# A change to a kernel

A Trainium2 kernel in raw Bass. Each change is traced through the code before it is run; then its result is given, and at the end why.

## The inputs

From the reference program:

~~~python
D_MODEL = 1024
BATCH = 1
SEQ = 1024
DEPTH = 1
D_MIX = D_MODEL
SB_HEAD_DIM = 64
D_SB = D_MIX // 2
SB_HEADS = D_SB // SB_HEAD_DIM
BLOCK_Q = 128
D_LRU = D_MIX // 4
LRU_BLOCKS = 4
LRU_BLOCK = D_LRU // LRU_BLOCKS
LRU_CONV_WIDTH = 4
LRU_C = 8.0
D_CONF = D_MIX // 4
CONF_CONV_WIDTH = 31
D_IN = 3 * D_SB + 2 * D_LRU + 2 * D_CONF
N_GROUPS = 4
EXPERTS_PER_GROUP = 8
N_EXPERTS = N_GROUPS * EXPERTS_PER_GROUP
TOP_K_FINE = 2
D_EXPERT = D_MODEL // 2
MOE_BLOCK = 256
EPS = 1e-6
DEPTH_2 = 2
GRID_W = 64
CTX_LEN = 256
DEEPNORM_ALPHA = (2 * DEPTH_2) ** 0.25
DEEPNORM_BETA = (8 * DEPTH_2) ** -0.25
LN_EPS = 1e-6
N_EVEN = (DEPTH_2 + 1) // 2
N_ODD = DEPTH_2 // 2
GLA_HEADS = 4
GLA_DK = 64
GLA_DV = 128
GLA_QK_W = GLA_HEADS * GLA_DK
GLA_V_W = GLA_HEADS * GLA_DV
GLA_GATE_RANK = 16
GLA_TAU = 16.0
GLA_CHUNK = 64
MLA_HEADS = 8
MLA_NOPE = 64
MLA_ROPE = 32
MLA_V = 64
MLA_Q_RANK = 256
MLA_KV_RANK = 128
MLA_V_W = MLA_HEADS * MLA_V
MLA_SCALE = (MLA_NOPE + MLA_ROPE) ** -0.5
def setup_inputs(seed=0):
    out = dict(first_inputs(seed))
    for name, value in second_inputs(seed + 1).items():
        if name != "x":
            out[name + "_2"] = value
    return out
def setup_inputs(seed=0):
    import zlib
    import numpy as np
    out = dict(_drawn_inputs(seed))
    spreads = {}
    factors = {'k_norm_g': 2.785,
     'lru_ba': 8.0,
     'lru_bx': 6.201,
     'conf_ln_b': 4.255,
     'conf_pw_b': 2.903,
     'ctx_2': 8.0,
     'c_ctx_2': 4.153,
     'ada_b_2': 5.148,
     'gla_b_2': 8.0,
     'gla_norm_g_2': 8.0,
     'mla_q_norm_g_2': 8.0,
     'mla_w_uq_2': 6.905,
     'mla_kv_norm_g_2': 8.0,
     'sgu_b_2': 4.841}
    for name, (base, spread) in spreads.items():
        noise = np.random.default_rng([zlib.crc32(name.encode()), seed]).standard_normal(out[name].shape)
        drawn = base * np.exp(spread * noise) if base else spread * noise
        out[name] = jnp.asarray(drawn.astype(out[name].dtype))
    for name, factor in factors.items():
        out[name] = (out[name] * factor).astype(out[name].dtype)
    return out
~~~

## The kernel

This version passes the check below. Parts that the changes do not touch are left out, as marked.

~~~python
from contextlib import ExitStack
import concourse.bass as bass
from concourse import mybir
F32 = mybir.dt.float32
F32R = mybir.dt.float32r
I32 = mybir.dt.int32
U32 = mybir.dt.uint32
ALU = mybir.AluOpType
ACT = mybir.ActivationFunctionType
AX = mybir.AxisListType.X
ADD, SUB, MUL, MAX, MIN = ALU.add, ALU.subtract, ALU.mult, ALU.max, ALU.min
EPS = 1e-6
# ... lines 13 to 16 left out
    def up(self, *key):
        self.n += self.step
        assert not Signal.settled or self.count[key] == self.n, (self.sem, key)
        self.count[key] = self.n
        return self.sem, self.step
    def at(self, *key):
        return self.sem, self.count[key] if Signal.settled else self.count.get(key, 0)
# ... lines 24 to 26 left out
    def up(self, *key):
        return self.base.up(self.stage, *key)
    def at(self, *key):
        return self.base.at(self.stage, *key)
# ... lines 31 to 42 left out
    def wait_ge(self, sem, value):
        if value > self.had.get(id(sem), 0):
            self.had[id(sem)] = value
            self.e.wait_ge(sem, value)
    def then(self, ins, sig, *key):
        ins.then_inc(*sig.up(*key))
        self.wait_ge(*sig.at(*key))
class Ring:
    def __init__(self, banks):
        self.banks, self.bank, self.before, self.empty = banks, {}, {}, {}
        self.start()
    def start(self):
        self.at, self.held = {}, {}
    def take(self, key, order):
        n = self.at.get(order, 0)
        self.at[order] = n + 1
        return self.take_bank(key, order[n % len(order)])
    def take_bank(self, key, b):
        self.bank[key] = b
        self.before[key] = self.held.get(b)
        self.held[b] = key
        return self.banks[b]
    def ps(self, *key):
        return self.banks[self.bank[key]]
    def emptied(self, *key):
        return self.empty.get(self.before[key], [])
    def frees(self, key, *counts):
        self.empty[key] = list(counts)
# ... lines 71 to 73 left out
T = 1024
NT = 8
D = 1024
# ... lines 77 to 90 left out
    same = (s // 64) == (t // 64)
# ... lines 92 to 122 left out
def build(nc, A, out):
    constants_at = {}
    at = 0
# ... lines 126 to 132 left out
    with ctx:
        MEM = ctx.enter_context(nc.sbuf_tensor("mem", [128, 401 * K4 // 2], F32))
        mem_at = nc.sbuf_base - 401 * K4 * 2
        CS = ctx.enter_context(nc.sbuf_tensor("cst", [128, NC - 256], F32))
        SM = ctx.enter_context(nc.sbuf_tensor("small", [128, 552], F32))
        PSM = ctx.enter_context(nc.psum_tensor("psm", [128, 8, 512], F32))
        PB = Ring([PSM[:, i, :] for i in range(8)])
# ... lines 140 to 146 left out
        def mem(kb, shape, p=128):
            n = 1
            for s in shape:
                n *= s
            o = round(kb * K4)
            ap = MEM[0:p, o:o + n]
            if len(shape) == 2:
                ap = ap.rearrange("p (a b) -> p a b", a=shape[0])
            if len(shape) == 3:
                ap = ap.rearrange("p (a b c) -> p a b c", a=shape[0], b=shape[1])
            return ap
# ... lines 158 to 163 left out
        def cst(name):
            o, n = constants_at[name]
            return CS[:, o:o + n]
# ... lines 167 to 172 left out
        def mm(p, o, l, r, start, stop):
            return p.e.matmul(o, l, r, start=start, stop=stop, skip_group_check=True)
# ... lines 175 to 179 left out
        def take(p, *key, order=ALL):
            ps = PB.take(key, order)
            for count in PB.emptied(*key):
                p.wait_ge(*count)
            return ps
        def take_bank(p, b, *key):
            ps = PB.take_bank(key, b)
            for count in PB.emptied(*key):
                p.wait_ge(*count)
            return ps
# ... lines 190 to 196 left out
        def rsqrt(p, o, src, n, s, *key):
            p.then(p.e.activation(o, src, ACT.Ln, scale=1.0 / n, bias=epsc[0:o.shape[0], 0:1]), s, "ln", *key)
            return p.e.activation(o, o, ACT.Exp, scale=-0.5)
        X = mem(0, [NT, D])
# ... lines 201 to 242 left out
            def frees(self, i, count):
                self.free[i] = count
# ... lines 245 to 263 left out
        slot_in = {kb: load(f"slot{kb}_in") for kb in (64, 72, 80, 88, 96, 104, 112, 128, 144, 147, 160)}
        def piece(kb, src, col, n=256):
# ... lines 266 to 276 left out
        mv = small(16)
        mvv = mv.rearrange("p (t k) -> p t k", k=2)
        rs8 = small(8)
        nb8 = small(8)
        sq8 = small(8)
        def bn_row(p, s, i, src, arrived=None):
# ... lines 283 to 287 left out
            p.e.bn_aggr(mvv[:, i, :], b).then_inc(*s.up("mv", i))
        class Turned:
# ... lines 290 to 310 left out
            def mean_square_vector(self, p, q=None):
                a, b = self.part(q)[0], self.part(q)[-1] + 1
                p.wait_ge(*self.dve.at("mv", b - 1))
                if not self.center:
                    p.then(p.e.tensor_tensor(sq8[:, a:b], mvv[:, a:b, 0], mvv[:, a:b, 0], MUL), self.dve, "sq", q)
                    p.e.tensor_tensor(sq8[:, a:b], sq8[:, a:b], mvv[:, a:b, 1], ADD).then_inc(*self.dve.up("ms", q))
            def stats_scalar(self, p, q=None):
                a, b = self.part(q)[0], self.part(q)[-1] + 1
                if not self.center:
                    p.wait_ge(*self.dve.at("ms", q))
                    src = sq8[:, a:b]
                else:
                    p.wait_ge(*self.dve.at("mv", b - 1))
                    src = mvv[:, a:b, 1]
                rsqrt(p, rs8[:, a:b], src, 1, self.act, "rs", q).then_inc(*self.act.up("rs", q))
            def center_vector(self, p, q=None):
                a, b = self.part(q)[0], self.part(q)[-1] + 1
                p.wait_ge(*self.act.at("rs", q))
                p.e.scalar_tensor_tensor(nb8[:, a:b], mvv[:, a:b, 0], -1.0, rs8[:, a:b], MUL, MUL).then_inc(*self.dve.up("nb", q))
            def norm_vector(self, p, q=None):
                if self.center:
                    p.wait_ge(*self.dve.at("nb", q))
                p.wait_ge(*self.act.at("rs", q))
# ... lines 334 to 340 left out
            def norm_scalar(self, p, q=None):
                if self.center:
                    p.wait_ge(*self.dve.at("nb", q))
                p.wait_ge(*self.act.at("rs", q))
# ... lines 345 to 402 left out
        XRP = mem(160, [2, 1027])
# ... lines 404 to 549 left out
        def qk_tail_tensor(p, k):
            ps = take(p, "qs", k, order=SB_ if k < 14 else LB_)
            p.wait_ge(*in_act.at("sq", k))
            mm(p, ps[:, :], cst("bd64"), sqb[k % 4], True, True).then_inc(*in_pe.up("qs", k))
        SPLIT_AT = {1: 5, 5: 6, 9: 7, 13: 8, 14: 9}
        def project_scalar(p, lru, conf):
# ... lines 556 to 578 left out
            for k, (e, half) in enumerate(QKT):
# ... lines 580 to 582 left out
                p.e.activation(sqb[k % 4], PB.ps("qk", k), ACT.Square).then_inc(*in_act.up("sq", k))
# ... lines 584 to 600 left out
        def qk_tail_scalar(p, k):
# ... lines 602 to 604 left out
            rsqrt(p, rb[k % 2], PB.ps("qs", k), 64, in_act, "r", k).then_inc(*in_act.up("r", k))
# ... lines 606 to 673 left out
        def lru_scalar(p):
# ... lines 675 to 680 left out
            for j in range(2):
                LT = XRP[:, j, 0:1024]
# ... lines 683 to 709 left out
                p.e.activation(LT, LT, ACT.Exp, scale=0.5).then_inc(*lru_act.up("root", j))
                for _ in range(4):
                    yield
        def lru_vector(p):
# ... lines 714 to 729 left out
            for j in range(2):
                LT = XRP[:, j, 0:1024]
                for _ in range(5):
                    yield
                for half in range(2):
                    s0 = slice(512 * half, 512 * half + 512)
                    p.wait_ge(*lru_act.at("2t", j, half))
                    p.e.tensor_tensor(LT[:, s0], LT[:, s0], LTM, SUB).then_inc(*lru_dve.up("one", j, half))
# ... lines 738 to 752 left out
        def conf_tensor(p):
# ... lines 754 to 760 left out
            for half in range(2):
                p.wait_ge(*conf_act.at("sq", half, 1))
# ... lines 763 to 765 left out
                s0 = slice(512 * half, 512 * half + 512)
                p.wait_ge(*conf_dve.at("silu", half, 1))
                p.wait_ge(*pw_in.at())
                for j in range(2):
                    cb = take(p, "cw", half, j, order=AZ)
                    mm(p, cb[:, :], pw[:, 0, 128 * j:128 * j + 128], CA[:, 0, s0], True, False)
                    mm(p, cb[:, :], pw[:, 1, 128 * j:128 * j + 128], CA[:, 1, s0], False, True).then_inc(*conf_pe.up("pw", half, j))
# ... lines 773 to 775 left out
        def conf_scalar(p):
            for _ in range(62):
                yield
            for half in range(2):
                s0 = slice(512 * half, 512 * half + 512)
                for j in range(2):
# ... lines 782 to 784 left out
                    p.e.activation(CQ[:, j, :], CA[:, j, s0], ACT.Square).then_inc(*conf_act.up("sq", half, j))
# ... lines 786 to 790 left out
                rsqrt(p, CR, PB.ps("cs", half), 256, conf_act, "r", half).then_inc(*conf_act.up("r", half))
                PB.frees(("cs", half), conf_act.at("ln", "r", half))
                for j in range(2):
                    p.wait_ge(*conf_dve.at("ln", half, j))
                    p.e.activation(CQ[:, j, :], CA[:, j, s0], ACT.Sigmoid).then_inc(*conf_act.up("e", half, j))
# ... lines 796 to 804 left out
        def conf_vector(p):
# ... lines 806 to 818 left out
            for half in range(2):
                s0 = slice(512 * half, 512 * half + 512)
# ... lines 821 to 826 left out
            for half in range(2):
                s0 = slice(512 * half, 512 * half + 512)
# ... lines 829 to 833 left out
                for j in range(2):
                    p.wait_ge(*conf_act.at("e", half, j))
                    p.e.tensor_tensor(CA[:, j, s0], CA[:, j, s0], CQ[:, j, :], MUL).then_inc(*conf_dve.up("silu", half, j))
# ... lines 837 to 858 left out
        wo_act, wo_dve, wo_pe = [Later(x, "wo") for x in (at_act, at_dve, at_pe)]
        def attention_sync(p):
# ... lines 861 to 864 left out
            for i in range(NT):
                if i == 6:
                    p.wait_ge(*wo_dve.at(1))
                p.e.dma_start(X[:, i, :], xs[:, i, :]).then_inc(*x_in[i].up("again"))
# ... lines 869 to 898 left out
                        out_sums_tensor(p, 0, t, take_bank(p, (7, 0)[t], "on", 0, t))
        def keys_tensor(p, s):
            hp, qt = ITEMS[s]
            n = 128 * qt + 128
            for c in range(1 + qt // 4):
# ... lines 904 to 907 left out
                for h in range(2):
                    q0 = 64 * h
# ... lines 910 to 957 left out
        def attention_scalar(p, conf):
# ... lines 959 to 961 left out
            p.e.activation(STEP[:, 383:384], cst("ident")[:, 127:128], ACT.Copy).then_inc(*at_act.up("step"))
# ... lines 963 to 1026 left out
        def left_vector(p, s):
# ... lines 1028 to 1031 left out
            for h in range(2):
                keep = KP[s % 3][:, h, 0:n][:, ::-1]
                p.e.tensor_tensor_scan(keep, keep, zero.broadcast_to([128, n]), 1.0, MUL, ADD).then_inc(*at_dve.up("left", s, h))
# ... lines 1035 to 1048 left out
        NSQ = [mem(kb, [512]) for kb in (TB, TB + 2, TB + 4, TB + 6, 144, 146, 148, 150)]
        NR = [mem(kb, [512]) for kb in (152, 154, 156, 158, 152, 154)]
        YH = [rounded(48 + 4 * j, 1024) for j in range(8)]
# ... lines 1052 to 1057 stand in the diff
        def out_sums_tensor(p, half, t, ps):
            j0, j1 = GROUPS[t]
            for j in range(j0, j1):
                p.wait_ge(*on_act.at("sq", half, j))
                last = mm(p, ps[:, :], cst("ones"), NSQ[j], j == j0, j == j1 - 1)
            last.then_inc(*on_pe.up("sum", half, t))
        def attention_read(p):
            p.wait_ge(*at_pe.at("pv", N_AT // 2 - 1))
        def out_squares_scalar(p, half, t):
            j0, j1 = GROUPS[t]
            if half:
                p.wait_ge(*on_pe.at("sum", 0, t))
            for j in range(j0, j1):
                p.e.activation(NSQ[j], yt(j)[:, 512 * half:512 * half + 512], ACT.Square).then_inc(*on_act.up("sq", half, j))
# ... lines 1072 to 1077 left out
        def out_rsqrt(p, half, t):
            j0, j1 = GROUPS[t]
            p.wait_ge(*on_pe.at("sum", half, t))
            rsqrt(p, NR[3 * half + t], PB.ps("on", half, t), 128 * (j1 - j0), on_act, half, t).then_inc(*on_act.up("r", half, t))
# ... lines 1082 to 1089 left out
        def out_lo_vector(p, half, t):
            s0 = slice(512 * half, 512 * half + 512)
            j0, j1 = GROUPS[t]
            for j in range(j0, j1):
                p.wait_ge(*on_act.at("hi", half, j))
                p.e.tensor_tensor(YL[j][:, s0], yt(j)[:, s0], YH[j][:, s0].bitcast(F32), SUB).then_inc(*on_dve.up("lo", half, j))
        def w_out_part(p, i, q, js, ps, first, end):
            for j in js:
                last = mm3(p, ps[:, :], Y2, WO2_, j, slice(128 * i, 128 * i + 128), slice(512 * q, 512 * q + 512),
                           first and j == js[0], end and j == js[-1])
            if end:
                last.then_inc(*wo_pe.up(i, q))
        def w_out_tensor(p):
            own, mixed = (4, 5, 6, 7), (0, 1, 2, 3)
            p.wait_ge(*wo_dve.at(7))
            for i in range(3):
                for q in range(2):
                    ps = take(p, "wo", i, q)
                    for j in own:
                        p.wait_ge(*on_dve.at("lo", 0, j))
                        w_out_part(p, i, q, (j,), ps, j == own[0], False)
                    if i == 0 and q == 0:
                        out_sums_tensor(p, 0, 2, take(p, "on", 0, 2))
            p.wait_ge(*wo_dve.at(3))
            p.wait_ge(*on_dve.at("lo", 0, 3))
            for i in range(3):
                for q in range(2):
                    w_out_part(p, i, q, mixed, PB.ps("wo", i, q), False, True)
                if i == 0:
                    for t in range(3):
                        out_sums_tensor(p, 1, t, take(p, "on", 1, t))
# ... lines 1121 to 1127 stand in the diff
                out_hi_scalar(p, 0, t)
            p.wait_ge(*at_dve.at("y", N_AT // 2 - 1))
            out_squares_scalar(p, 0, 2)
# ... lines 1131 to 1141 left out
        def w_out_vector(p):
# ... lines 1143 to 1151 left out
            for i in range(NT):
                p.wait_ge(*x_in[i].at("again"))
                for q in range(2):
                    s_ = slice(512 * q, 512 * q + 512)
                    p.wait_ge(*wo_pe.at(i, q))
                    p.e.tensor_tensor(X[:, i, s_], PB.ps("wo", i, q), X[:, i, s_], ADD).then_inc(*wo_dve.up("x", i, q))
                    PB.frees(("wo", i, q), wo_dve.at("x", i, q))
                if i == 0:
                    for t in range(3):
                        out_rows_vector(p, 1, t)
                    for t in range(3):
# ... lines 1163 to 1175 stand in the diff
            p.e.dma_start(cnd[:, 0:8], A["c_2"][0].rearrange("(p c) -> p c", c=8)).then_inc(*cond_in.up("c"))
            p.e.dma_start(cnd[:, 8:16], A["c_ctx_2"].rearrange("(p c) -> p c", c=8)).then_inc(*cond_in.up("all"))
            p.wait_ge(*on_pe.at("sum", 1, 2))
            p.e.memset(SCP, 0.0).then_inc(*ada_pool_.up("zero"))
        def ada_silu(p):
            p.wait_ge(*cond_in.at("all"))
# ... lines 1182 to 1195 stand in the diff
                    if a < b:
                        p.e.dma_start(dst[:, a - n0:b - n0],
                                      A["ada_w_2"][l].rearrange("(p c) n -> p c n", c=8)[:, 2 * k + h, a - 3072 * l:b - 3072 * l]
                                      ).then_inc(*ada_slot(i).up("ada", i, h, l))
# ... lines 1200 to 1210 stand in the diff
                ada_fetch(p, i)
        def ada_tensor(p, i0, i1):
            for i in range(i0, i1):
                g, k = i // 4, i % 4
                ps = take_bank(p, 5 + g, "ada", g) if k == 0 else PB.ps("ada", g)
                if k == 0:
                    p.wait_ge(*ada_act.at("silu"))
# ... lines 1218 to 1224 stand in the diff
                        last = mm(p, ps[32 * j:32 * j + 32, :], SCP[:, 2 * k + h, :], mem(ADA_AT[i][h], [2048])[:, 512 * j:512 * j + 512],
                                  False, k == 3 and h == 1)
# ... lines 1227 to 1232 stand in the diff
                n = 4 * g + j
# ... lines 1234 to 1310 stand in the diff
            for s in shape:
                n *= s
# ... lines 1313 to 1316 left out
        L = tmp(8, 36)
        LC, LF = L[:, :, 0:4], L[:, :, 4:36]
        i4 = cst("iota")[:, 0:4].unsqueeze(1).broadcast_to([128, 8, 4])
        i32_ = cst("iota")[:, 0:32].unsqueeze(1).broadcast_to([128, 8, 32])
# ... lines 1321 to 1338 left out
        def onehot(p, o, i, v, n, iota, idx, *key):
            p.then(p.e.tensor_tensor(o, i, bcast(v, n), ALU.is_equal), rt_dve, "eq", *key)
            p.then(p.e.tensor_scalar(o, o, -64.0, 64.0, MUL, ADD), rt_dve, "far", *key)
            p.then(p.e.tensor_tensor(o, o, iota, ADD), rt_dve, "at", *key)
            p.then(p.e.tensor_reduce(idx, o, AX, MIN), rt_dve, "first", *key)
# ... lines 1344 to 1347 left out
            p.then(p.e.tensor_scalar(o, o, 12582912.0, None, SUB), rt_dve, "whole", *key)
        def router_vector(p):
# ... lines 1350 to 1356 stand in the diff
            p.then(e.tensor_reduce(mc, LC, AX, MAX), rt_dve, "mc")
            e.tensor_tensor(ec, LC, bcast(mc, 4), SUB).then_inc(*rt_dve.up("ec"))
# ... lines 1359 to 1362 left out
            p.then(e.tensor_copy(mask.rearrange("p a (g e) -> p a g e", g=4), oc.unsqueeze(3).broadcast_to([128, 8, 4, 8])),
# ... lines 1364 to 1400 left out
            p.then(e.scalar_tensor_tensor(OV, PO, -float(CAP), CAPS.unsqueeze(1).broadcast_to([128, 8, 32]), ADD, ALU.is_ge), rt_dve, "over")
            p.then(e.tensor_tensor(OV, OV, BO.unsqueeze(1).broadcast_to([128, 8, 32]), MUL), rt_dve, "moved")
            p.then(e.tensor_tensor(PO, PO, OV, ADD), rt_dve, "slot")
            p.then(e.scalar_tensor_tensor(PO, RANK.unsqueeze(1).broadcast_to([128, 8, 32]), 128.0, PO, MUL, ADD), rt_dve, "place")
            for k, o in enumerate((o1, o2)):
                p.then(e.tensor_tensor(OV, PO, o, MUL), rt_dve, "of", k)
# ... lines 1407 to 1410 left out
            p.then(e.tensor_tensor(RH, cst("iota")[:, 0:NBLK].unsqueeze(1).broadcast_to([128, 16, NBLK]),
                                   BLK.unsqueeze(2).broadcast_to([128, 16, NBLK]), ALU.is_equal), rt_dve, "in block")
            e.tensor_tensor(RH, RH, cst("row").unsqueeze(2).broadcast_to([128, 16, NBLK]), MUL).then_inc(*rt_dve.up("row in block"))
            p.wait_ge(*rt_dve.at("slot in block"))
            for i in range(4):
                s_ = slice(4 * i, 4 * i + 4)
                e.tensor_tensor(SL[:, s_, :], cst("iota").unsqueeze(1).broadcast_to([128, 4, 128]),
                                SLOT[:, s_].unsqueeze(2).broadcast_to([128, 4, 128]), ALU.is_equal).then_inc(*rt_dve.up("in slot", i))
            io15 = cst("iota")[:, 0:15].unsqueeze(2).broadcast_to([128, 15, 32])
            p.then(e.tensor_tensor(EB, NVI.unsqueeze(1).broadcast_to([128, 15, 32]), io15, ALU.is_le), rt_dve, "eb")
# ... lines 1421 to 1442 left out
            p.then(e.tensor_reduce(SPARE, RIVAL, AX, ADD), rt_dve, "order")
# ... lines 1444 to 1448 left out
            p.then(p.e.scalar_tensor_tensor(ROW, ps, -1.0, ROW, ADD, ADD), rt_dve, "row")
# ... lines 1450 to 1462 left out
        def router_tensor(p):
            ps = take(p, "pos", order=FEW)
# ... lines 1465 to 1468 left out
            ps = take(p, "tot", order=FEW)
            p.wait_ge(*rt_dve.at("tot"))
            mm(p, ps[:, 0:32], cst("ones"), TOT, True, True).then_inc(*rt_pe.up("tot"))
        def table_tensor(p):
            ps = take(p, "tab", order=FEW)
# ... lines 1474 to 1478 left out
        def rows_pool(p):
            p.wait_ge(*n2_dve.at("h", 7))
# ... lines 1481 to 1500 left out
        for n, (nm, c, w) in turns:
            if n < NMB:
                for q in range(2):
                    for m, rank in enumerate(BLOCKS[n]):
# ... lines 1505 to 1509 left out
        WE = Pieces("experts", pieces, slot_in)
# ... lines 1511 to 1520 left out
        y_out = [load("y0_out"), load("y1_out")]
        moe_pe, moe_act, moe_dve, moe_pool = sig("moe_pe"), sig("moe_act"), sig("moe_dve"), sig("moe_pool")
# ... lines 1523 to 1530 stand in the diff
                if rank not in whose:
                    p.wait_ge(*rt_dve.at("experts in order"))
# ... lines 1533 to 1538 left out
                WE.fetch(p, i, *first.get(i, []), found=found)
# ... lines 1540 to 1544 left out
        def gather(p, n):
# ... lines 1546 to 1549 left out
            p.e.indirect_dma_start(out=XGB[k], out_offset=None, in_=h2d,
                                   in_offset=bass.IndirectOffsetOnAxis(ap=TAB[:, BLOCK_AT[n]:BLOCK_AT[n] + 1].bitcast(U32), axis=0),
                                   bounds_check=T - 1, oob_is_err=False).then_inc(*rows_in[k].up(n))
        def scatter(p, n):
# ... lines 1554 to 1556 left out
            p.e.indirect_dma_start(out=y2d, out_offset=bass.IndirectOffsetOnAxis(ap=TROW[:, BLOCK_AT[n]:BLOCK_AT[n] + 1].bitcast(U32), axis=0),
                                   in_=YBE[k], in_offset=None, bounds_check=2 * T - 1, oob_is_err=False).then_inc(*y_out[k].up(n))
        def experts_pool(p):
            p.wait_ge(*rt_dve.at("tab"))
            p.wait_ge(*h2_out.at(3))
            p.wait_ge(*h2_rest_out.at(7))
            gather(p, 0)
            p.wait_ge(*ada_pe.at(11))
# ... lines 1565 to 1586 left out
        def turn_tensor(p, n):
            k = n % 2
            p.wait_ge(*rows_in[k].at(n))
            for q in range(2):
                ps = take_bank(p, q, "x", n, q)
                for c in range(4):
                    last = p.e.transpose(ps[:, 128 * c:128 * c + 128], XGB[k][:, 4 * q + c::8], cst("ident"))
# ... lines 1594 to 1600 left out
        def block_products(p, n, ps, x, xf, mine, c, s_, first, end):
# ... lines 1602 to 1795 left out
        def overflow_pool(p):
            for k in range(2):
                p.e.memset(XGO[k], 0.0).then_inc(*ov_pool.up(k))
            for b in range(NOV):
# ... lines 1800 to 1803 left out
                p.e.indirect_dma_start(out=XGO[k], out_offset=None, in_=h2d,
                                       in_offset=bass.IndirectOffsetOnAxis(ap=TAB[:, NMB + b:NMB + b + 1].bitcast(U32), axis=0),
                                       bounds_check=T - 1, oob_is_err=False).then_inc(*ov_rows[k].up(b))
# ... lines 1807 to 1809 left out
        def overflow_scatter(p, b):
# ... lines 1811 to 1813 left out
            p.e.indirect_dma_start(out=y2d, out_offset=bass.IndirectOffsetOnAxis(ap=TROW[:, NMB + b:NMB + b + 1].bitcast(U32), axis=0),
                                   in_=YBE[k], in_offset=None, bounds_check=2 * T - 1, oob_is_err=False).then_inc(*ov_y[k].up(b))
# ... lines 1816 to 1895 left out
        def moves_pool(p, tiles_):
            for i in tiles_:
                p.e.tensor_copy(XC[i], X[:, i, :]).then_inc(*moe_pool.up("moved", i))
# ... lines 1899 to 2065 left out
        def values_by_chunks(p, tiles_, w, nrm, group, order, then=None):
# ... lines 2067 to 2134 left out
        def latents_tensor(p):
            for t, (src, gain, nj, o, n, k) in enumerate(LATENTS):
                yield
                ps = take(p, "lat", t)
                for j in range(nj):
                    p.wait_ge(*ln_act.at("sq", k + j))
# ... lines 2141 to 2143 left out
        def latents_scalar(p):
# ... lines 2145 to 2151 left out
            for t, (src, gain, nj, o, n, k) in enumerate(LATENTS):
                for j in range(nj):
                    if t >= 3:
                        p.wait_ge(*ln_pe.at(t - 2))
                    p.e.activation(MSQ[(k + j) % 4][:, 0:n], src[:, j, o:o + n], ACT.Square).then_inc(*ln_act.up("sq", k + j))
# ... lines 2157 to 2160 left out
                rsqrt(p, MR[t % 2][:, 0:n], PB.ps("lat", t)[:, 0:n], 128 * nj, ln_act, t).then_inc(*ln_act.up("r", t))
# ... lines 2162 to 2623 left out
            p.e.tensor_copy(SS[:, state_order(k)[0], :], PB.ps("s0", u)[:, 0:128]).then_inc(*gl_dve.up("s", u, 0))
# ... lines 2625 to 2639 left out
        def gla_norm_vector(p, tau, heads):
            for n_ in heads:
                h, s0 = 2 * tau + n_ // 2, slice(512 * (n_ % 2), 512 * (n_ % 2) + 512)
# ... lines 2643 to 2671 left out
        ROPES = [(g_, half) for g_ in range(2) for half in range(2)]
# ... lines 2673 to 2768 left out
                    p.e.activation(MV[:, a, :], PB.ps("mv", a), ACT.Copy).then_inc(*up_act.up("mv", a))
# ... lines 2770 to 2778 left out
        def turned_queries_scalar(p, a, b):
            k, s0 = ROPES.index((a, b)), slice(512 * b, 512 * b + 512)
            p.wait_ge(*up_dve.at("qr", k))
            for q in (1, 3):
                p.e.activation(QT[64:96, 4 * a + q, s0], RQ[k % 2][32 * q:32 * q + 32, :], ACT.Copy).then_inc(*up_act.up("qt", k, q))
        def up_vector(p):
            gla_read(p)
            p.wait_ge(*rope_in.at())
            for half in range(2):
                s0 = slice(512 * half, 512 * half + 512)
# ... lines 2789 to 2793 left out
                p.e.tensor_tensor(RT1[64:96, :], PB.ps("kr", half)[64:96, :], ROP[64:96, 1, s0], MUL).then_inc(*up_dve.up("krs", half))
# ... lines 2795 to 2798 left out
            for name, a, b in UP:
# ... lines 2800 to 2809 left out
                elif name == "rope":
                    k, s0 = ROPES.index((a, b)), slice(512 * b, 512 * b + 512)
                    p.wait_ge(*up_pe.at("qp", k))
                    p.wait_ge(*(up_dve.at("qr", k - 1) if k else up_dve.at("kr", 1)))
                    p.e.tensor_tensor(RT1, PB.ps("qp", k), ROP[:, 1, s0], MUL).then_inc(*up_dve.up("qs", k))
# ... lines 2815 to 2818 left out
                    p.e.tensor_copy(QT[64:96, 4 * a + 2, s0], RQ[k % 2][64:96, :]).then_inc(*up_dve.up("qt", k))
# ... lines 2820 to 2838 left out
        def up_done(p):
            p.wait_ge(*up_pe.at("mv", 9))
            p.wait_ge(*up_act.at("mv", 9))
# ... lines 2842 to 2881 left out
        def ones_scalar(p, n):
            P, hd = divmod(n, 2)
            p.e.activation(KHI[P][hd][96:97, :], cst("ones")[96:97, 0:1].broadcast_to([1, 1280]), ACT.Copy).then_inc(*ml_act.up("ones", P, hd))
# ... lines 2885 to 2981 left out
        def scores_of_pair(p, t):
            hp, half, i = STEPS[t]
            P, s0, k0 = hp % 2, slice(512 * half, 512 * half + 512), slice(128 * i, 128 * i + 128)
            for hd in range(2):
# ... lines 2986 to 2993 left out
                mm(p, ps[:, :], KLO[h][0:96, k0], QHI[P][hd][0:96, s0], False, True).then_inc(*ml_pe.up("s", t, hd))
# ... lines 2995 to 3006 left out
        def values_tensor(p, t):
# ... lines 3008 to 3011 left out
            p.wait_ge(*up_act.at("mv", 9))
# ... lines 3013 to 3019 left out
        def sums_tensor(p, t):
# ... lines 3021 to 3023 left out
            ps = PB.ps("sum", hp, half)
# ... lines 3025 to 3031 left out
            last.then_inc(*ml_pe.up("sum", t))
        def latent_scalar(p):
            p.wait_ge(*up_pe.at("mv", 9))
            for t in range(len(STEPS) + 6):
# ... lines 3036 to 3047 left out
                if 0 <= t - 5 < 80 and STEPS[t - 5][2] == 9:
                    hp, half, i = STEPS[t - 5]
                    p.wait_ge(*ml_pe.at("sum", t - 5))
                    if hp + half:
                        p.wait_ge(*ml_dve.at("o", *((hp, 0) if half else (hp - 1, 1))))
                    p.then(p.e.activation(RSUM, PB.ps("sum", hp, half), ACT.Ln), ml_act, "ln", hp, half)
# ... lines 3054 to 3068 left out
        def latent_pool(p):
            up_done(p)
            for t, (hp, half, i) in enumerate(STEPS[:-1]):
                if i % 5:
# ... lines 3073 to 3077 left out
                    if i % 5 == 1:
                        if g == 15:
                            p.wait_ge(*ml_dve.at("y", 2, 1))
                        elif g >= 2:
                            p.wait_ge(*ml_pe.at("sum", 5 * g - 6))
# ... lines 3083 to 3087 left out
        class Post:
# ... lines 3089 to 3105 left out
            def rows_sync(self, p):
                l = self.layer
                p.wait_ge(*ada_out.at(11))
                p.e.dma_start(self.G, ada_d[l, 0:1, 2048:3072].broadcast_to([128, 1024])).then_inc(*self.rows_in[0].up())
                p.e.dma_start(self.P1, A["post_ln_g_2"][l:l + 1, :].broadcast_to([128, 1024])).then_inc(*self.rows_in[1].up())
                p.e.dma_start(self.P2, A["post_ln_b_2"][l:l + 1, :].broadcast_to([128, 1024])).then_inc(*self.rows_in[2].up())
# ... lines 3112 to 3155 left out
            def scalar(self, p, beside=lambda i: None):
                for i in range(NT):
                    p.wait_ge(*self.dve.at("mv", i))
                    rsqrt(p, rs8[:, i:i + 1], mvv[:, i, 1:2], 1, self.act, i).then_inc(*self.act.up("r", i))
# ... lines 3160 to 3167 left out
            def vector(self, p, beside=lambda i: None):
                self.before(p)
                p.wait_ge(*self.rows_in[0].at())
                for i in range(NT):
# ... lines 3172 to 3184 left out
                    p.e.scalar_tensor_tensor(nb8[:, i:i + 1], mvv[:, i, 0:1], -1.0, rs8[:, i:i + 1], MUL, MUL).then_inc(*self.dve.up("nb", i))
# ... lines 3186 to 3207 left out
        def latent_done(p):
            p.wait_ge(*ml_dve.at("y", 3, 1))
            p.wait_ge(*ml_pe.at("pv", 79))
            p.wait_ge(*ml_pe.at("sum", 79))
# ... lines 3212 to 3246 left out
        def odd_sync(p):
            for i in range(NT):
# ... lines 3249 to 3253 left out
                p.e.dma_start(x3d[i], X[:, i, :]).then_inc(*x_in[i].up("kept again"))
            p.wait_ge(*nO.pe.at(0, 7))
            p.e.dma_start(DFC, A["k_small"][:, NC - 256:NC]).then_inc(*dfc_in.up())
            p.e.dma_start(SGUB, A["sgu_b_2"].rearrange("a g t -> a (g t)").broadcast_to([128, 512])).then_inc(*sgub_in.up())
# ... lines 3258 to 3331 left out
        def odd_scalar(p):
# ... lines 3333 to 3351 left out
            for n, (name, j0) in enumerate(CHANNELS):
                if n == 4:
                    p.wait_ge(*od_dve.at("mv", 31))
                    rsqrt(p, VR, VMV[:, :, 1], 1, od_act, "v").then_inc(*od_act.up("vr"))
# ... lines 3356 to 3416 left out
        def odd_vector(p):
# ... lines 3418 to 3429 left out
            for i in range(8):
                p.wait_ge(*od_act.at("v", i))
                for g_ in range(4):
                    n_ = 4 * i + g_
                    p.then(p.e.bn_stats(VST[:, n_, :], VT[:, i, 128 * g_:128 * g_ + 128]), od_dve, "bn", n_)
                    p.e.bn_aggr(VMV[:, n_, :], VST[:, n_, :]).then_inc(*od_dve.up("mv", n_))
# ... lines 3436 to 3493 left out
        def spatial_vector(p):
            p.wait_ge(*sgub_in.at())
            for g_ in range(4):
                for half in range(2):
                    k = 2 * g_ + half
                    u = UT[:, g_, half_of(half)]
                    bb = SGUB[:, 128 * g_:128 * g_ + 128].unsqueeze(1).broadcast_to([128, 4, 128])
# ... lines 3501 to 3530 left out
        def out_sync(p):
# ... lines 3532 to 3537 left out
            p.wait_ge(*h2_out.at(3))
            p.wait_ge(*h2_rest_out.at(7))
# ... lines 3540 to 3557 left out
        def tensor(e):
# ... lines 3559 to 3561 left out
            project_tensor(p, lru_tensor(p), conf)
            attention_tensor(p, conf)
# ... lines 3564 to 3572 stand in the diff
            even_tensor(p, latents_tensor(p))
            gla_tensor(p)
# ... lines 3575 to 3637 left out
        for engine in (tensor, scalar, vector, gpsimd, sync):
# ... lines 3639 to 3665 left out
~~~

## The check

Each version is built for the chip and then run in the instruction-level simulator with its race detector on. The run must end, and the outputs must be finite and agree with the reference within bounds. A version can fail by a data race, a semaphore race, a deadlock, NaN or inf, wrong values, a read of memory that it has not written, or a refusal by the build. The simulator fills memory that was never written with NaN and refuses most reads of bytes that still belong to an earlier tile.

## Change 1, to the kernel above

~~~diff
--- before.py
+++ after.py
@@ -1052,6 +1052,7 @@
         YL = [rounded(32 + 4 * j if j < 4 else 152.25 + 4 * j, 1024) for j in range(8)]
         Y2, WO2_ = Two(YH, YL), Two(WH, WL)
         GROUPS = ((4, 6), (6, 8), (0, 4))
+        WOB = (0, 1, 2, 3)
         on_pe, on_act, on_dve = sig("on_pe"), sig("on_act"), sig("on_dve")
         def yt(j):
             return YT[:, j, :] if j < 4 else YB[:, j - 4, :] if j < 6 else YC[:, j - 6, :]
@@ -1121,7 +1122,13 @@
             for i in range(3, NT):
                 p.wait_ge(*on_dve.at("lo", i // 4, 3))
                 for q in range(2):
-                    w_out_part(p, i, q, own + mixed, take(p, "wo", i, q), True, True)
+                    w_out_part(p, i, q, own + mixed, take(p, "wo", i, q, order=WOB), True, True)
+                if i == 3:
+                    ada_tensor(p, 0, 1)
+                elif i == 4:
+                    ada_tensor(p, 1, 2)
+                elif i == 5:
+                    rows_turned_tensor(p, 0, (4, 6))
         def w_out_scalar(p):
             attention_read(p)
             for t in range(2):
@@ -1163,13 +1170,19 @@
                         out_lo_vector(p, 1, t)
                 p.wait_ge(*wo_dve.at("x", i, 1))
                 bn_row(p, n2_dve, i, X[:, i, :])
+                for g, (a, b) in enumerate(ROWS):
+                    if i == b - 1:
+                        rows_square_vector(p, g)
+                        if g == 1:
+                            rows_turned_vector(p, 0)
+                        rows_scaled_vector(p, g)
         ada_d = nc.dram_tensor("ada_d", [2, 2, 3072], F32).ap()
         cnd = small(16)
         SCP = mem(192.5, [8, 32])
-        BIA = mem(193.5, [512], p=12)
+        BIA = mem(193.5, [256], p=24)
         ARW = [mem(kb, [512]) for kb in (32, 51.5, 53.5)]
-        ADA_AT = [(144, 152), (184.5, 104), (64, 72), (80, 88), (160, 168), (112, 120), (184.5, 176), (64, 72), (80, 88), (160, 168), (112, 120),
-                  (184.5, 176)]
+        ADA_AT = [(184.5, 104), (144, 152), (64, 72), (80, 88), (160, 168), (112, 120), (176, 96), (64, 72), (80, 88), (160, 168), (112, 120), (176, 96)]
+        ADA_AFTER = {7: 2, 8: 3, 9: 4, 10: 5, 11: 6}
         cond_in, bias_in, ada_out = load("cond_in"), load("ada_bias_in"), load("ada_out")
         ada_pe, ada_act, ada_pool_ = sig("ada_pe"), sig("ada_act"), sig("ada_pool")
         def ada_pool(p):
@@ -1182,14 +1195,13 @@
             p.wait_ge(*ada_pool_.at("zero"))
             p.e.activation(SCP[:, :, 0:2], cnd.rearrange("p (m c) -> p c m", m=2), ACT.Silu).then_inc(*ada_act.up("silu"))
         def ada_slot(i):
-            return slot_in[{184.5: 104}.get(ADA_AT[i][0], ADA_AT[i][0])]
+            return slot_in[{184.5: 104, 176: 96}.get(ADA_AT[i][0], ADA_AT[i][0])]
         def ada_fetch(p, i):
             g, k = i // 4, i % 4
-            if i >= 5:
-                p.wait_ge(*ada_pe.at(i - 5))
-            if i == 5:
-                p.wait_ge(*n2_pe.at("t", 0, 7))
-                p.wait_ge(*h2_out.at(3))
+            if i in ADA_AFTER:
+                p.wait_ge(*ada_pe.at(ADA_AFTER[i]))
+            elif i >= 2:
+                p.wait_ge(*wo_pe.at(7, 1))
             for h in range(2):
                 dst, n0 = mem(ADA_AT[i][h], [2048]), 2048 * g
                 for l, (a, b) in enumerate(((n0, min(n0 + 2048, 3072)), (max(n0, 3072), n0 + 2048))):
@@ -1200,11 +1212,11 @@
         def ada_landed(i):
             return ada_slot(i).at("ada", i, 1, 0 if i < 4 else 1)
         def ada_sync(p):
+            p.wait_ge(*on_pe.at("sum", 1, 2))
+            p.e.dma_start(BIA, A["ada_b_2"].rearrange("l (h n) -> (l h) n", n=256)).then_inc(*bias_in.up())
+            ada_fetch(p, 0)
             p.wait_ge(*on_dve.at("y", 1, 3))
-            ada_fetch(p, 0)
-            p.wait_ge(*on_pe.at("sum", 1, 2))
             ada_fetch(p, 1)
-            p.e.dma_start(BIA, A["ada_b_2"].rearrange("l (h n) -> (l h) n", n=512)).then_inc(*bias_in.up())
             p.e.dma_start(G2R, A["norm2_g"].broadcast_to([128, 1024])).then_inc(*g2_in.up())
             norm2_sync(p)
             for i in range(2, 12):
@@ -1218,7 +1230,9 @@
                     p.wait_ge(*bias_in.at())
                     for j in range(4):
                         n = 4 * g + j
-                        mm(p, ps[32 * j:32 * j + 32, :], cst("ident")[0:12, n:n + 1].broadcast_to([12, 32]), BIA, True, False)
+                        for v in range(2):
+                            mm(p, ps[32 * j:32 * j + 32, 256 * v:256 * v + 256],
+                               cst("ident")[0:24, 2 * n + v:2 * n + v + 1].broadcast_to([24, 32]), BIA, v == 0, False)
                 p.wait_ge(*ada_landed(i))
                 for h in range(2):
                     for j in range(4):
@@ -1227,6 +1241,7 @@
                 last.then_inc(*ada_pe.up(i))
         def ada_rows(p, g):
             p.wait_ge(*ada_pe.at(4 * g + 3))
+            p.wait_ge(*wo_pe.at(7, 1))
             p.then(p.e.activation(ARW[g], PB.ps("ada", g), ACT.Copy), ada_act, "rows", g)
             PB.frees(("ada", g), ada_act.at("rows", g))
             for j in range(4):
@@ -1234,77 +1249,105 @@
                 p.e.dma_start(ada_d[n // 6, :, 512 * (n % 6):512 * (n % 6) + 512], ARW[g][32 * j:32 * j + 2, :]).then_inc(*ada_out.up(n))
         h2d = nc.dram_tensor("h2d", [T, D], F32).ap()
         y2d = nc.dram_tensor("y2d", [2 * T, D], F32).ap()
-        H2T = mem(128, [8, T])
-        WR = mem(33, [8, 36])
+        H2T = [mem(kb, [8, 512]) for kb in (144, 128)]
+        WR = mem(194.5, [8, 36])
         G2R = mem(196, [1024])
-        H2 = [mem(kb, [D]) for kb in (112, 116, 120, 124, 96, 100, 104, 108)]
+        H2 = [mem(kb, [D]) for kb in (184.5, 188.5, 104, 108)] * 2
+        ROWS = ((0, 4), (4, 6), (6, 7), (7, 8))
         LT = mem(60, [512])
         FEW = (0, 1, 2, 3, 4)
         wr_in, g2_in, h2_out, h2_rest_out = load("wr_in"), load("g2_in"), load("h2_out"), load("h2_rest_out")
         n2_pe, n2_act, n2_dve = sig("n2_pe"), sig("n2_act"), sig("n2_dve")
         def norm2_sync(p):
-            p.wait_ge(*wo_pe.at(7, 1))
             p.e.dma_start(WR[:, :, 0:4], A["router_coarse"][0].rearrange("(p c) g -> p c g", c=8)).then_inc(*wr_in.up("c"))
             p.e.dma_start(WR[:, :, 4:36], A["router_fine"][0].rearrange("(p c) g -> p c g", c=8)).then_inc(*wr_in.up("all"))
+        def rows_square_vector(p, g):
+            a, b = ROWS[g]
+            p.wait_ge(*n2_dve.at("mv", b - 1))
+            p.then(p.e.tensor_tensor(sq8[:, a:b], mvv[:, a:b, 0], mvv[:, a:b, 0], MUL), n2_dve, "sq", g)
+            p.e.tensor_tensor(sq8[:, a:b], sq8[:, a:b], mvv[:, a:b, 1], ADD).then_inc(*n2_dve.up("ms", g))
+        def rows_scaled_vector(p, g):
+            a, b = ROWS[g]
+            p.wait_ge(*n2_act.at("rs", g))
+            p.wait_ge(*g2_in.at())
+            if g == 0:
+                p.wait_ge(*ada_pe.at(0))
+            else:
+                p.wait_ge(*n2_pe.at("t", 0, 7))
+                p.wait_ge(*h2_out.at(3))
+            for i in range(a, b):
+                p.e.scalar_tensor_tensor(H2[i], X[:, i, :], rs8[:, i:i + 1], G2R, MUL, MUL).then_inc(*n2_dve.up("h", i))
+        def rows_turned_vector(p, q):
+            for c in range(1, 8, 2):
+                p.wait_ge(*n2_pe.at("t", q, c))
+                p.wait_ge(*(wo_pe.at(7, 1) if q else ada_pe.at(1)))
+                p.e.tensor_copy(H2T[q][:, c, :], PB.ps("h2", q, c)).then_inc(*n2_dve.up("t", q, c))
+                PB.frees(("h2", q, c), n2_dve.at("t", q, c))
         def norm2_vector(p):
-            p.wait_ge(*n2_dve.at("mv", 7))
-            p.then(p.e.tensor_tensor(sq8, mvv[:, :, 0], mvv[:, :, 0], MUL), n2_dve, "sq")
-            p.e.tensor_tensor(sq8, sq8, mvv[:, :, 1], ADD).then_inc(*n2_dve.up("ms"))
-            p.wait_ge(*n2_act.at("rs"))
-            p.wait_ge(*g2_in.at())
-            for q in range(2):
-                for j in range(4):
-                    i = 4 * q + j
-                    if i == 6:
-                        p.wait_ge(*ada_pe.at(1))
-                    p.e.scalar_tensor_tensor(H2[i], X[:, i, :], rs8[:, i:i + 1], G2R, MUL, MUL).then_inc(*n2_dve.up("h", i))
-                for c in range(1, 8, 2):
-                    p.wait_ge(*n2_pe.at("t", q, c))
-                    p.e.tensor_copy(H2T[:, c, 512 * q:512 * q + 512], PB.ps("h2", q, c)).then_inc(*n2_dve.up("t", q, c))
-                    PB.frees(("h2", q, c), n2_dve.at("t", q, c))
+            rows_turned_vector(p, 1)
+        def rows_turned_scalar(p, q):
+            for c in range(0, 8, 2):
+                p.wait_ge(*n2_pe.at("t", q, c))
+                p.wait_ge(*(wo_pe.at(7, 1) if q else ada_pe.at(1)))
+                p.e.activation(H2T[q][:, c, :], PB.ps("h2", q, c), ACT.Copy).then_inc(*n2_act.up("t", q, c))
+                PB.frees(("h2", q, c), n2_act.at("t", q, c))
+        def rows_root_scalar(p, g):
+            a, b = ROWS[g]
+            p.wait_ge(*n2_dve.at("ms", g))
+            rsqrt(p, rs8[:, a:b], sq8[:, a:b], 1, n2_act, "rs", g).then_inc(*n2_act.up("rs", g))
+        def rows_out_scalar(p, g):
+            for i in range(*ROWS[g]):
+                p.wait_ge(*n2_dve.at("h", i))
+                p.e.dma_start(h2d[128 * i:128 * i + 128, :], H2[i]).then_inc(*(h2_rest_out if g else h2_out).up(i))
         def norm2_scalar(p):
             ada_silu(p)
             p.e.preload_act_table_set(LN_EXP)
-            p.wait_ge(*n2_dve.at("ms"))
-            rsqrt(p, rs8, sq8, 1, n2_act, "rs").then_inc(*n2_act.up("rs"))
-            for q in range(2):
+            rows_root_scalar(p, 0)
+            rows_out_scalar(p, 0)
+            rows_root_scalar(p, 1)
+            rows_turned_scalar(p, 0)
+            rows_out_scalar(p, 1)
+            rows_root_scalar(p, 2)
+            rows_out_scalar(p, 2)
+            rows_root_scalar(p, 3)
+            rows_out_scalar(p, 3)
+            logits_scalar(p, 0)
+            rows_turned_scalar(p, 1)
+            logits_scalar(p, 1)
+            PB.frees(("logits",), n2_act.at("logits", 1))
+        def logits_scalar(p, q):
+            s0 = slice(256 * q, 256 * q + 256)
+            p.wait_ge(*n2_pe.at("logits", q))
+            p.e.activation(LT[0:36, s0], PB.ps("logits")[0:36, s0], ACT.Copy)
+            p.e.activation(LT[64:100, s0], PB.ps("logits")[64:100, s0], ACT.Copy).then_inc(*n2_act.up("logits", q))
+        def rows_turned_tensor(p, q, order):
+            for c in range(8):
+                ps = take(p, "h2", q, c, order=order)
                 for j in range(4):
-                    i = 4 * q + j
-                    p.wait_ge(*n2_dve.at("h", i))
-                    p.e.dma_start(h2d[128 * i:128 * i + 128, :], H2[i]).then_inc(*(h2_rest_out if q else h2_out).up(i))
-                for c in range(0, 8, 2):
-                    p.wait_ge(*n2_pe.at("t", q, c))
-                    p.e.activation(H2T[:, c, 512 * q:512 * q + 512], PB.ps("h2", q, c), ACT.Copy).then_inc(*n2_act.up("t", q, c))
-                    PB.frees(("h2", q, c), n2_act.at("t", q, c))
-            p.wait_ge(*n2_pe.at("logits"))
-            p.e.activation(LT[0:36, :], PB.ps("logits")[0:36, :], ACT.Copy)
-            p.e.activation(LT[64:100, :], PB.ps("logits")[64:100, :], ACT.Copy).then_inc(*n2_act.up("logits"))
-            PB.frees(("logits",), n2_act.at("logits"))
-        def norm2_tensor(p):
-            ada_tensor(p, 0, 2)
-            for q in range(2):
-                for c in range(8):
-                    ps = take(p, "h2", q, c, order=FEW)
-                    for j in range(4):
-                        p.wait_ge(*n2_dve.at("h", 4 * q + j))
-                        last = p.e.transpose(ps[:, 128 * j:128 * j + 128], H2[4 * q + j][:, c::8], cst("ident"))
-                    last.then_inc(*n2_pe.up("t", q, c))
-                ada_tensor(p, 2 + q, 3 + q)
-            ps = take(p, "logits", order=FEW)
+                    p.wait_ge(*n2_dve.at("h", 4 * q + j))
+                    last = p.e.transpose(ps[:, 128 * j:128 * j + 128], H2[4 * q + j][:, c::8], cst("ident"))
+                last.then_inc(*n2_pe.up("t", q, c))
+        def logits_tensor(p, q):
+            ps = PB.ps("logits") if q else take_bank(p, 7, "logits")
             p.wait_ge(*wr_in.at("all"))
             for c in range(8):
-                for q in range(2):
-                    p.wait_ge(*(n2_dve if c % 2 else n2_act).at("t", q, c))
-                    last = mm(p, ps[64 * q:64 * q + 36, :], WR[:, c, :], H2T[:, c, 512 * q:512 * q + 512], c == 0, c == 7)
-            last.then_inc(*n2_pe.up("logits"))
-            p.wait_ge(*n2_act.at("logits"))
+                p.wait_ge(*(n2_dve if c % 2 else n2_act).at("t", q, c))
+                for r in range(2):
+                    last = mm(p, ps[64 * r:64 * r + 36, 256 * q:256 * q + 256], WR[:, c, :], H2T[q][:, c, 256 * r:256 * r + 256],
+                              c == 0, c == 7)
+            last.then_inc(*n2_pe.up("logits", q))
+        def norm2_tensor(p):
+            logits_tensor(p, 0)
+            rows_turned_tensor(p, 1, FEW)
+            logits_tensor(p, 1)
             for i in range(NT):
-                q0 = 64 * (i // 4)
-                ps = PB.ps("tokens", i // 4) if i % 4 else take(p, "tokens", i // 4, order=FEW)
-                last = p.e.transpose(ps[:, 36 * (i % 4):36 * (i % 4) + 36], LT[q0:q0 + 36, 128 * (i % 4):128 * (i % 4) + 128],
-                                     cst("ident")[q0:q0 + 36, q0:q0 + 36])
+                q, h, j = i // 4, i % 4 // 2, i // 4 * 2 + i % 2
+                p.wait_ge(*n2_act.at("logits", q))
+                ps = PB.ps("tokens", h) if j else take(p, "tokens", h, order=FEW)
+                last = p.e.transpose(ps[:, 36 * j:36 * j + 36], LT[64 * h:64 * h + 36, 128 * j:128 * j + 128],
+                                     cst("ident")[64 * h:64 * h + 36, 64 * h:64 * h + 36])
             last.then_inc(*n2_pe.up("tokens"))
-            ada_tensor(p, 4, 8)
+            ada_tensor(p, 2, 9)
         rt_at = [34.5]
         def tmp(*shape):
             n = 1
@@ -1350,7 +1393,8 @@
             e = p.e
             p.wait_ge(*n2_pe.at("tokens"))
             for q in range(2):
-                last = e.tensor_copy(L[:, 4 * q:4 * q + 4, :], PB.ps("tokens", q)[:, 0:144].rearrange("p (a b) -> p a b", a=4))
+                last = e.tensor_copy(L.rearrange("p (a q b) n -> p q a (b n)", a=2, q=2)[:, q],
+                                     PB.ps("tokens", q)[:, 0:144].rearrange("p (a b) -> p a b", a=2))
             p.then(last, rt_dve, "logits")
             for q in range(2):
                 PB.frees(("tokens", q), rt_dve.at("logits"))
@@ -1523,8 +1567,7 @@
         def cols(parts, n):
             return [x[:, 128 * c:128 * c + 128] for x in parts for c in range(n)]
         def experts_sync(p):
-            first = {0: [n2_pe.at("t", 1, 7), h2_rest_out.at(7)], 1: [ada_pe.at(7)], 2: [ada_pe.at(8)],
-                     3: [ada_pe.at(10)], 4: [n2_pe.at("logits")], 5: [n2_pe.at("logits")], 6: [ada_pe.at(9)]}
+            first = {0: [ada_pe.at(11), h2_rest_out.at(7), n2_pe.at("t", 1, 7)], 1: [ada_pe.at(7)], 2: [ada_pe.at(8)], 3: [ada_pe.at(10)], 4: [n2_pe.at("logits", 1)], 5: [n2_pe.at("logits", 1)], 6: [ada_pe.at(9)]}
             whose = {r: r for r in range(HEADS)}
             for i in range(len(pieces)):
                 nm, c, rows_, rank, n = source[i]
@@ -3564,9 +3607,9 @@
             w_out_tensor(p)
             norm2_tensor(p)
             router_tensor(p)
-            ada_tensor(p, 8, 10)
+            ada_tensor(p, 9, 11)
             table_tensor(p)
-            ada_tensor(p, 10, 12)
+            ada_tensor(p, 11, 12)
             experts_tensor(p)
             context_tensor(p)
             overflow(p, "tensor", overflow_tensor)
~~~

### Trace

1. The diff in order.
 - WOB, an order of banks 0 to 3, for the last five `w_out` tiles. After tiles 3, 4 and 5 come ada 0, ada 1, and the first half's transposes on banks 4 and 6.
 - The norm2 square, scale and copy work moves into `w_out_vector`, by ROWS.
 - BIA becomes [24, 256]; ADA_AT is changed; ADA_AFTER is added; 176 maps to slot 96.
 - `ada_sync` is reordered; `ada_fetch` and `ada_rows` get new waits; the bias goes in as two matmuls.
 - H2T splits (144, 128); WR moves to 194.5; H2 becomes four slots used twice.
 - Logits are made in two halves in bank 7; tokens are re-indexed; ada 2 to 8 follow tokens.
 - `router_vector` copies through a new view of L; `first` is changed; the ada ranges shift.

2. Banks in `w_out`. Tiles 3 to 7 take (0,1), (2,3), (0,1), (2,3), (0,1). Does tile 5 overwrite tile 3 unread? `take` waits on `PB.emptied`, and `PB.frees(("wo", i, q), wo_dve.at("x", i, q))` supplies the count. ada 0 sits in bank 5, h2 in 4 and 6, logits in 7, so no open group shares a bank. Earlier `wo` holders go through the same waits. The frees of the `on` keys are in left-out lines.

3. Is there a wait cycle around tile 3?
 - Vector at i=3 does x(3), bn, square 0, then waits for `n2_act.at("rs", 0)`, `g2_in` and `ada_pe.at(0)`.
 - Tensor reaches ada 0 after tile 3. It waits for silu, bias and landing 0.
 - Sync needs sum(1,2), then y(1,3), both produced before tile 3. Fetch 0 has no other wait. Silu needs the Pool memset after sum(1,2).
 - ACT runs silu, then root 0 from `ms` 0.
 Every edge points backwards.

4. Around tile 5: tensor finishes wo(5), then transposes c=0 into bank 4, c=1 into 6; c=2 needs ACT's t(0,0). ACT's order is root 0, out 0, root 1, turned 0. Root 1 needs `ms` 1, which vector issues before `rows_turned_vector(p, 0)`. Vector's turned 0 needs t(0,1) and `ada_pe.at(1)`, already issued after tile 4. `rows_scaled_vector(p, 1)` needs rs 1, t(0,7) and h2_out(3); ACT issued those DMAs in out 0. At i=6 and 7, ACT's root 2 follows out 1, and out 1 needs only h(4), h(5). No cycle.

5. H2 slots. H2[4..7] reuse 184.5, 188.5, 104, 108. Could row 4 overwrite row 0 while it is still read? Groups 1 to 3 wait for `n2_pe.at("t", 0, 7)` and `h2_out.at(3)`, the full count of four DMAs; the Trainium skill's DMA page says the full increment means the data has landed. Group 0 waits for `ada_pe.at(0)`, the last read of ADA 0 at (184.5, 104). Later ADA pieces never use those places: (176, 96) spans 176–184 and 96–104.

6. ADA places. Fetches 2 to 6 wait for wo_pe(7,1); 7 to 11 wait for ada 2 to 6, matching (64,72), (80,88), (160,168), (112,120), (176,96) in order. YL[7] ends at 184.25 and YL[5] to YL[7] overlap 176–184, free after the last product. Slot 104's semaphore serves piece 0 and slot 96's serves pieces 6 and 11: 6 is issued after wo_pe(7,1); 11 follows ada_pe(6). No two pieces' loads are in flight on either.

7. Fetch 0 no longer waits for y(1,3). Is (184.5, 104) read by vector until then? Named tenants with printed addresses are NSQ at 144–152 and TB, and NR at 152–160. NR is what y would read, and fetch 1 (144, 152) keeps that wait. NSQ is finished at sum(1,2), which fetch 0 keeps. TB, YT, YB, YC and the weight places are in left-out lines; nothing printed shows a reader at 184.5 or 104 past sum(1,2).

8. Space, in KiB: SCP 192.5–193.5; BIA 256·4 = 1024 bytes to 194.5; WR 288·4 = 1152 bytes to 195.625; G2R 196–200; MEM ends at 200.5. There is no overlap. WR's DMA loses its wait on wo_pe(7,1), which guarded the old place at 33, inside YL[0].

9. Bias. Row 12l + h of the new BIA holds 256 columns; chunk n, half v is row 2n+v, at most 23. The v=0 matmul starts and clears the bank's bits in quadrant j; v=1 finds clear bits and overwrites columns 256–511. The Trainium skill's PSUM page states both effects. The ada products then accumulate on all 512 columns.

10. H2T. Half 0 at 144–160 is written after ada_pe(1), the last read of ADA 1. Half 1 at 128–144 waits for wo_pe(7,1). Both copy functions carry these waits.

11. Logits bank 7. With q=1, c=0 the start clears bits over the bank, data kept, and the q=0 group is finished. Does PE write bank 7 while ACT reads q=0? The first q=1 matmul waits for n2_act t(1,0), issued after `logits_scalar(p, 0)` on ACT, which the PSUM page calls a strict FIFO. Ada 8 takes bank 7 after `n2_act.at("logits", 1)`. Closed.

12. Tokens. Logits q, r hold tiles 4q+2r and 4q+2r+1 at LT partitions 64r, columns 256q. For i=6: q=1, h=1, j=2, so LT[64:100, 256:384], tile 6. For i=0 and 2, j=0 takes the banks; i=7 gives j=3. L's view has tile = 4a+2q+b; the source offset 72a+36b equals 36j with j=2a+b. Shapes are [128, 2, 72] on both sides, and (b n) is contiguous. FEW after eight h2 takes gives tokens banks 3 and 4, freed by h2(1,3) and h2(1,4).

13. Later ranges: 0–1, 1–2, 2–9, 9–11, 11–12 cover twelve pieces once. Experts piece 0 waits for ada_pe(11), whose fetch sync issued in `ada_sync`, plus t(1,7) and h2_rest_out(7), covering H2 and 96–104. Pieces 4 and 5 wait for logits 1, the last read of H2T. ARW[0] at 32 lies on YL[0]; `p.wait_ge(*wo_pe.at(7, 1))` in `ada_rows` guards it. Where `ada_rows` is called is left out.

14. No printed line leads to a failure. The riskiest new access is row 4's write into row 0's slot, closed by the waits on t(0,7) and h2_out(3); next is fetch 0's earlier start, partly resting on unprinted addresses. The forecast is a pass.

Verdict before the run: it passes the check (chance of passing: 80 in 100).

### Result

The version passed the check.

## Why change 1 passed

A near version failed with a data race:

~~~text
PsumBankConflict: PSUM bank conflict (core 0): PE WRITE(psm) and the earlier PE WRITE(psm) both use PSUM bank 4, partitions 0-31, and nothing orders them: the earlier instruction is PE instruction #2210 and engine PE is only synchronized with PE instructions through #2192. PSUM collision: two Tensor Engine matmuls from different row tiles (stationary operands at SBUF partitions 0 and 64, tiling mode 64x128) write the same PSUM bank quadrant (partitions 0-127 and 0-127) without ordering. The PE array runs different row tiles of one tiling mode concurrently; on trn2 this is NRT error 1004 (PSUM_COLLISION) at 4 or more fp32 columns per matmul and silently wrong sums at 1-2 columns.
[cut]
~~~

From that version to this one:

~~~diff
--- before.py
+++ after.py
@@ -1342,8 +1342,9 @@
             logits_tensor(p, 1)
             for i in range(NT):
-                q, r, o = i // 4, 64 * (i % 4 // 2), 256 * (i // 4) + 128 * (i % 2)
+                q, h, j = i // 4, i % 4 // 2, i // 4 * 2 + i % 2
                 p.wait_ge(*n2_act.at("logits", q))
-                ps = PB.ps("tokens", q) if i % 4 else take(p, "tokens", q, order=FEW)
-                last = p.e.transpose(ps[:, 36 * (i % 4):36 * (i % 4) + 36], LT[r:r + 36, o:o + 128], cst("ident")[r:r + 36, r:r + 36])
+                ps = PB.ps("tokens", h) if j else take(p, "tokens", h, order=FEW)
+                last = p.e.transpose(ps[:, 36 * j:36 * j + 36], LT[64 * h:64 * h + 36, 128 * j:128 * j + 128],
+                                     cst("ident")[64 * h:64 * h + 36, 64 * h:64 * h + 36])
             last.then_inc(*n2_pe.up("tokens"))
             ada_tensor(p, 2, 9)
@@ -1393,5 +1394,6 @@
             p.wait_ge(*n2_pe.at("tokens"))
             for q in range(2):
-                last = e.tensor_copy(L[:, 4 * q:4 * q + 4, :], PB.ps("tokens", q)[:, 0:144].rearrange("p (a b) -> p a b", a=4))
+                last = e.tensor_copy(L.rearrange("p (a q b) n -> p q a (b n)", a=2, q=2)[:, q],
+                                     PB.ps("tokens", q)[:, 0:144].rearrange("p (a b) -> p a b", a=2))
             p.then(last, rt_dve, "logits")
             for q in range(2):
~~~

The near version broke at the token transposes in `norm2_tensor`. Logits now come in halves, so each half's four tiles sit in `LT` at partitions 0–35 and 64–99.

The near version chose the bank by `q` and the stationary rows by `r = 64 * (i % 4 // 2)`. For i=0, 1 the rows start at 0 and for i=2, 3 at 64, all in the one bank `PB.ps("tokens", q)`, with nothing between the two row tiles. The message names exactly this: row tiles at partitions 0 and 64, one PSUM bank, 64x128 tiling. The pair is likely i=1 and i=2, the first change of row tile.

The passing version takes the bank from the same `h` that sets the rows, `PB.ps("tokens", h)` and `LT[64 * h:64 * h + 36, ...]`. One bank therefore only receives one row tile. The kernel before the change had this too: `q0 = 64 * (i // 4)` with bank `i // 4`.

`router_vector` then needs the view `(a q b)`, where tile 4a+2q+b reads column 72a+36b, that is 36j.

The rule is in the message and in the Trainium skill's PSUM page: different row tiles of one tiling mode must not write one PSUM bank quadrant at the same time, while queue order alone does not separate them.

On a chip. No chip run of this version is shown, and a pass in the simulator leaves that open.

The trace in hindsight. The forecast was right, but step 12, the deciding place, checked only indices, shapes and bank frees. It never asked which row tile writes which bank, so the real risk went unexamined.

Step 12 is also false, on the message's evidence, in "gives tokens banks 3 and 4". The near version mixes row tiles first in the bank of `tokens` 0, and the message names bank 4. With an order of five, `tokens` 1 then likely takes bank 0. The count of eight takes left out earlier ones that are not printed.

Step 1 is too broad about the copies: only the first half's vector copies move into `w_out_vector`, while `norm2_vector` keeps `rows_turned_vector(p, 1)`. The race does not turn on this.

Steps 2, 7 and 13 rested partly on left-out lines: the `on` frees, the unprinted addresses beside fetch 0, and the call of `ada_rows`. The pass settles those for the simulator only.

To carry over. When a change re-indexes transposes of fewer than 128 rows, check for each PSUM bank quadrant that all its writers of one tiling mode have stationary operands at the same start partition, or that a wait or an explicit drain separates the row tiles.
